# A change to a kernel

A Trainium2 kernel in raw Bass. Each change is traced through the code before it is run; then its result is given, and at the end why.

## The inputs

From the reference program:

~~~python
D_MODEL = 1024
BATCH = 1
SEQ = 256
DEPTH = 2
DEC_BATCH = 8
DEC_SEQ = 1
PAST_LEN = 2048
PAGE_SIZE = 128
POOL_WIDTH = D_MODEL // 2
LRU_WIDTH = D_MODEL - POOL_WIDTH
MIX_WIDTH = POOL_WIDTH + LRU_WIDTH
IN_WIDTH = POOL_WIDTH + 2 * LRU_WIDTH
POOL_WINDOWS = (2, 4, 8, 16)
N_POOL_GROUPS = len(POOL_WINDOWS)
POOL_GROUP_DIM = POOL_WIDTH // N_POOL_GROUPS
POOL_BUF = max(POOL_WINDOWS) - 1
N_LRU_HEADS = 8
LRU_HEAD_DIM = LRU_WIDTH // N_LRU_HEADS
CONV_WIDTH = 4
LRU_C = 8.0
D_FF = 128 * int(round(8 * D_MODEL / 3 / 128))
N_MOD = 9
ALPHA = (2 * DEPTH) ** 0.25
BETA = (8 * DEPTH) ** -0.25
LN_EPS = 1e-5
kernel_name = "hybrid_pool_rglru_macaron_deepnorm_step"
_drawn_inputs = setup_inputs
def setup_inputs(seed: int = 0) -> dict:
    key = jax.random.key(seed)
    ks = jax.random.split(key, 32)
    f32 = jnp.float32
    n = lambda k, s, sc: jax.random.normal(k, s, f32) * sc
    u = jax.random.uniform(ks[20], (DEPTH, LRU_WIDTH), f32, 0.9, 0.999)
    s = u ** (1.0 / LRU_C)
    lam = jnp.log(s) - jnp.log1p(-s)
    return {
        "x_prompt": n(ks[0], (BATCH, SEQ, D_MODEL), 1.0),
        "x_sample": n(ks[1], (DEC_BATCH, DEC_SEQ, D_MODEL), 1.0),
        "state_pool": n(ks[2], (DEPTH, DEC_BATCH, POOL_BUF, POOL_WIDTH), 1.0),
        "state_conv": n(ks[3], (DEPTH, DEC_BATCH, CONV_WIDTH - 1, LRU_WIDTH), 1.0),
        "state_rglru": n(ks[4], (DEPTH, DEC_BATCH, LRU_WIDTH), 0.5),
        "c_prompt": n(ks[5], (BATCH, D_MODEL), 1.0),
        "c_sample": n(ks[6], (DEC_BATCH, D_MODEL), 1.0),
        "w_ada": n(ks[7], (DEPTH, D_MODEL, N_MOD * D_MODEL), 0.1 * D_MODEL ** -0.5),
        "b_ada": n(ks[8], (DEPTH, N_MOD * D_MODEL), 0.01),
        "ffn1_wgu": n(ks[9], (DEPTH, D_MODEL, 2 * D_FF), D_MODEL ** -0.5),
        "ffn1_wdown": n(ks[10], (DEPTH, D_FF, D_MODEL), BETA * D_FF ** -0.5),
        "w_in": n(ks[11], (DEPTH, D_MODEL, IN_WIDTH), D_MODEL ** -0.5),
        "w_out": n(ks[12], (DEPTH, MIX_WIDTH, D_MODEL), BETA * MIX_WIDTH ** -0.5),
        "w_pool": n(ks[13], (DEPTH, N_POOL_GROUPS, POOL_GROUP_DIM, POOL_GROUP_DIM), POOL_GROUP_DIM ** -0.5),
        "pool_scale": 1.0 + n(ks[14], (DEPTH, POOL_WIDTH), 0.1),
        "conv_w": n(ks[15], (DEPTH, CONV_WIDTH, LRU_WIDTH), CONV_WIDTH ** -0.5),
        "conv_b": n(ks[16], (DEPTH, LRU_WIDTH), 0.01),
        "w_rg_a": n(ks[17], (DEPTH, N_LRU_HEADS, LRU_HEAD_DIM, LRU_HEAD_DIM), LRU_HEAD_DIM ** -0.5),
        "b_rg_a": n(ks[18], (DEPTH, LRU_WIDTH), 0.01),
        "w_rg_x": n(ks[19], (DEPTH, N_LRU_HEADS, LRU_HEAD_DIM, LRU_HEAD_DIM), LRU_HEAD_DIM ** -0.5),
        "b_rg_x": n(ks[21], (DEPTH, LRU_WIDTH), 0.01),
        "lru_lambda": lam,
        "ffn2_wgu": n(ks[22], (DEPTH, D_MODEL, 2 * D_FF), D_MODEL ** -0.5),
        "ffn2_wdown": n(ks[23], (DEPTH, D_FF, D_MODEL), BETA * D_FF ** -0.5),
        "ln_g": 1.0 + n(ks[24], (DEPTH, 3, D_MODEL), 0.02),
        "ln_b": n(ks[25], (DEPTH, 3, D_MODEL), 0.02),
    }
def setup_inputs(seed=0):
    import zlib
    import numpy as np
    out = dict(_drawn_inputs(seed))
    spreads = {}
    factors = {'b_rg_a': 26.194, 'b_rg_x': 8.0}
    for name, (base, spread) in spreads.items():
        noise = np.random.default_rng([zlib.crc32(name.encode()), seed]).standard_normal(out[name].shape)
        drawn = base * np.exp(spread * noise) if base else spread * noise
        out[name] = __import__('jax').numpy.asarray(drawn.astype(out[name].dtype))
    for name, factor in factors.items():
        out[name] = (out[name] * factor).astype(out[name].dtype)
    return out
~~~

## The kernel

This version passes the check below. Parts that the changes do not touch are left out, as marked.

~~~python
from contextlib import ExitStack
import concourse.bass as bass
from concourse import mybir
from concourse.alu_op_type import AluOpType as ALU
ACT = mybir.ActivationFunctionType
F32 = mybir.dt.float32
F32R = mybir.dt.float32r
AX_X = mybir.AxisListType.X
P = 128
SLOTS = 3
ADA_SLOTS = 4
WINDOWS = (2, 4, 8, 16)
VECTOR_STEPS = 174
class Own:
    def __init__(self, eng, sem):
        self.eng, self.sem, self.base, self.n = eng, sem, 0, 0
    def did(self, ins):
        ins.then_inc(self.sem, 1)
        self.n += 1
    def wait(self):
        self.eng.wait_ge(self.sem, self.base + self.n)
    def then(self, ins):
        self.did(ins)
        self.wait()
def trunk(nc: bass.Bass, x_prompt, x_sample, state_pool, state_conv, state_rglru, c_prompt, c_sample,
# ... lines 26 to 29 left out
    TP = x_prompt.shape[1]
    B = x_sample.shape[0]
    T = TP + B
    DT = D // P
    FT = ffn1_wdown.shape[1] // P
    WT = pool_scale.shape[1] // P
    BUF = state_pool.shape[2]
    CW = conv_w.shape[1]
# ... lines 38 to 43 left out
    assert (TP, DT, FT, WT, CW, HD, BUF) == (256, 8, 21, 4, 4, 64, 15)
    UP_UNITS, DOWN_UNITS, IN_UNITS, OUT_UNITS = FT, 12, 6, 6
    UNITS = 2 * (UP_UNITS + DOWN_UNITS) + IN_UNITS + OUT_UNITS
    UP = (0, UP_UNITS + DOWN_UNITS + IN_UNITS + OUT_UNITS)
    DOWN = (UP[0] + UP_UNITS, UP[1] + UP_UNITS)
    IN = DOWN[0] + DOWN_UNITS
# ... lines 50 to 56 stand in the diff
    N_PARAM = 17
    with ExitStack() as ctx:
        def sb(name, shape, dt=F32, c=ctx):
            return c.enter_context(nc.sbuf_tensor(name, shape, dt))
# ... lines 61 to 68 left out
        m_hi = sb("m_hi", [P, DT, T], F32R)
        m_lo = sb("m_lo", [P, DT, T], F32R)
# ... lines 71 to 73 left out
        with ExitStack() as c2:
            win_a = sb("win_a", [P, WT, BUF + T], c=c2)
            win_b = sb("win_b", [P, WT, BUF + T], c=c2)
            up = sb("up", [P, WT, BUF + T], c=c2)
            ul = sb("ul", [P, WT, CW - 1 + T], c=c2)
            xc = sb("xc", [P, WT, T], c=c2)
            rg = sb("rg", [P, WT, T], c=c2)
            ig = sb("ig", [P, WT, T], c=c2)
            av = sb("av", [P, WT, T], c=c2)
            tt = sb("tt", [P, WT, T], c=c2)
# ... lines 84 to 94 left out
        zsum = sb("zsum", [P, T])
# ... lines 96 to 106 left out
        inv_head = sb("inv_head", [P, WT, 16])
# ... lines 108 to 114 left out
        us = sb("us", [P, WT, B, BUF + 1])
        uls = sb("uls", [P, WT, B, CW])
        prod = sb("prod", [P, WT, B, CW])
        small = sb("small", [P, WT, B])
        h0 = sb("h0", [P, WT, B])
        wp = sb("wp", [P, WT, P])
        wg = sb("wg", [P, 2, WT, P])
# ... lines 122 to 127 stand in the diff
        pscT, cbT, baT, bxT, lamT = (qT[:, WT * i:WT * (i + 1)] for i in (0, 5, 6, 7, 8))
        cwT = qT[:, WT:5 * WT].rearrange("p (k m) -> p k m", k=CW)
        c8, nc8 = sp[:, 0], sp[:, 1]
# ... lines 131 to 139 left out
        units_done = sem("units_done")
        gate_read = sem("gate_read")
        up_read = sem("up_read")
        pair_read = sem("pair_read")
# ... lines 144 to 149 left out
        m_hi_done = sem("m_hi_done")
        m_ready = sem("m_ready")
# ... lines 152 to 163 left out
        x_ready = sem("x_ready")
        coef_ready = sem("coef_ready")
        sample_full = sem("sample_full")
        in_read = sem("in_read")
        gates_read = sem("gates_read")
        gelu_done = sem("gelu_done")
        xc_ready = sem("xc_ready")
        gate_mm = sem("gate_mm")
        sig_done = sem("sig_done")
        pooled_ready = sem("pooled_ready")
        pool_mm = sem("pool_mm")
        ypool_done = sem("ypool_done")
        decay_done = sem("decay_done")
        ratio_ready = sem("ratio_ready")
        root_done = sem("root_done")
        ylru_done = sem("ylru_done")
        scan_done = sem("scan_done")
        out_read = sem("out_read")
# ... lines 182 to 192 left out
        vector_steps = sem("vector_steps")
# ... lines 194 to 201 left out
        def _(sync):
            with sync.Fori(0, DEPTH) as l:
                def slot_free(unit):
                    sync.wait_ge(lo_split, l * UNITS + unit + 1)
                def load_unit(unit, slot, halves):
                    slot_free(unit)
                    for dst, src in halves:
                        sync.dma_start(dst, src).then_inc(w_landed[slot], 16)
                def tiles(slot, c):
# ... lines 211 to 214 left out
                def load_down(f, pair, third, unit):
                    dst, src = tiles(third, 2 * P), down_view[f][l, third, pair]
                    load_unit(unit, third, [(dst[:, 0:4], src[:, 0:4]), (dst[:, 4:7], src[:, 4:7])])
                def load_ada(v):
                    for c in range(CHUNKS):
                        sync.wait_ge(ada_used, l * (NMOD * CHUNKS) + (v * CHUNKS + c + 1))
                        sync.dma_start(ada_raw[:, c], ada_view[l, v, c]).then_inc(ada_landed[c], 16)
# ... lines 222 to 235 left out
                load_ada(G1)
                load_downs(0, 0, 2)
                load_ada(S2)
# ... lines 239 to 262 stand in the diff
            sync.dma_start(y_prompt.rearrange("o (a p) d -> p (o a) d", p=P), y_rows).then_inc(y_stored, 16)
            sync.dma_start(y_sample.rearrange("b o d -> (b o) d"), ys_rows[:]).then_inc(y_stored, 16)
            sync.wait_ge(y_stored, 32)
        @block.gpsimd
        def _(pool):
# ... lines 268 to 271 left out
            pool.memset(wg[:], 0.0).then_inc(consts, 1)
            for g, w in enumerate(WINDOWS):
                pool.memset(inv_head[:, g, w - 1:16], 1.0 / w).then_inc(consts, 1)
                for t in range(w - 1):
                    pool.memset(inv_head[:, g, t:t + 1], 1.0 / (t + 1)).then_inc(consts, 1)
# ... lines 277 to 284 left out
            with pool.Fori(0, DEPTH) as l:
                def load(dst, src):
                    pool.dma_start(dst, src).then_inc(param_landed, 16)
# ... lines 288 to 304 left out
                pool.dma_start(pool_sample[l, :, 0:BUF - 1], state_pool[l, :, 1:BUF]).then_inc(stored, 16)
                pool.dma_start(conv_sample[l, :, 0:CW - 2], state_conv[l, :, 1:CW - 1]).then_inc(stored, 16)
                for i, (g, b) in enumerate(((last_ln[:, 0], last_ln[:, 1]), (ln_gT[:, 0], ln_bT[:, 0]),
# ... lines 308 to 311 left out
                    for m in range(DT):
                        pool.wait_ge(normed, l * (3 * DT) + (i * DT + m + 1))
                        pool.tensor_tensor(x[:, m], z[:, m], wide(g), ALU.mult).then_inc(x_scaled, 1)
                    for m in range(DT):
                        pool.wait_ge(x_scaled, l * (3 * DT) + (i * DT + m + 1))
                        pool.tensor_tensor(x[:, m], x[:, m], wide(b), ALU.add).then_inc(x_ready, 1)
                pool.wait_ge(rows_ready, (l + 1) * 3)
                for dst, a, b in ((pool_prompt[l, 0], 0, BUF), (pool_sample[l, :, BUF - 1], BUF, BUF + B),
# ... lines 320 to 322 left out
                    pool.dma_start(dst, s_rows[a:b, :]).then_inc(stored, 16)
                pool.wait_ge(stored, (l + 1) * (8 * 16))
        @block.tensor
        def _(pe):
            def transpose_rows(out, rows):
                return pe.transpose(out, rows, ident[0:rows.shape[0], 0:rows.shape[0]])
            pe.wait_ge(consts, 6 + WT + sum(w - 1 for w in WINDOWS))
# ... lines 330 to 334 left out
            for m in range(DT):
# ... lines 336 to 340 left out
                transpose_rows(b[:, TP:T], xs_rows[:, m * P:(m + 1) * P]).then_inc(init_out, 1)
            pe.wait_ge(init_read, 1)
            pe.wait_ge(normed, DT)
            def layer(l):
                def unit_ready(unit):
                    pe.wait_ge(lo_split, l * UNITS + unit + (1 + SLOTS))
# ... lines 347 to 352 left out
                def ada_part(v, h):
                    if h == 0:
                        pe.wait_ge(mod_read, l * NMOD + (v + 1))
                    for c in (2 * h, 2 * h + 1):
                        pe.wait_ge(ada_landed[c], (l * NMOD + (v + 1)) * 16)
                    pe.wait_ge(part_ready, l * (NMOD * HALVES) + (v * HALVES + h + 1))
                    for k in range(DT):
                        for g in range(4):
                            c, a = 2 * h + g // 2, P * (g % 2)
                            mm = pe.matmul(bank[ADA_PART[h]][32 * g:32 * g + 32, 0:P], cT[:, k, :],
                                           ada_raw[:, c, k, a:a + P], start=k == 0, stop=k == DT - 1,
                                           tile_position=(0, 32 * g))
                            if k == DT - 1 and g % 2:
                                mm.then_inc(ada_used, 1)
                def ada_turn(v, h):
                    pe.wait_ge(part_ready, l * (NMOD * HALVES) + (v * HALVES + h + 3))
# ... lines 369 to 379 stand in the diff
                def variance(i):
                    for m in range(DT):
                        if m % 2 == 0:
# ... lines 383 to 395 stand in the diff
                    for third in range(3):
                        unit_ready(half * 6 + (DOWN[f] + 3 * pair + third))
                        pe.wait_ge(h_ready, l * (2 * FT) + (f * FT + 7 * (third + 1) + 1))
                        if third == 0:
                            pe.wait_ge(up_read, l * (2 * FT) + (f * FT + FT - 2 + pair + 3))
                            pe.wait_ge(pair_read, l * 8 + half * 2 + (f * 4 + pair + 1))
# ... lines 402 to 406 left out
                        mm.then_inc(units_done, 1)
                def feed_forward(f, vectors):
                    with pe.Fori(0, UP_UNITS // SLOTS) as r:
                        for j in range(SLOTS):
# ... lines 411 to 417 left out
                            for k in range(DT):
                                if j == 0:
                                    inputs_ready(f * (2 * DT + 2), k)
                                mm = product(bank[2 * j][:, 0:T], *weight(j, k), m_hi[:, k], m_lo[:, k],
                                             k == 0, k == DT - 1)
                            mm.then_inc(gate_done, 1)
                            pe.wait_ge(up_read, turn)
                            for k in range(DT):
# ... lines 426 to 432 stand in the diff
                            if pair == 1:
                                ada(vectors[1])
                    else:
                        with pe.Fori(0, 2) as half:
                            for pair in range(2):
# ... lines 438 to 440 left out
                for m in range(WT):
                    transpose_rows(bank[0][:, m * 120:(m + 1) * 120], s_rows[0:B * BUF, m * P:(m + 1) * P])
                for m in range(WT):
                    transpose_rows(bank[1][:, m * 32:(m + 1) * 32], r_rows[:, m * P:(m + 1) * P])
                transpose_rows(bank[1][:, 128:248], p_rows[0:120, :])
# ... lines 446 to 456 stand in the diff
                                inputs_ready(DT, k)
# ... lines 458 to 480 stand in the diff
                    if i % 3 == 0:
                        inputs_ready(2 * DT, kh)
                    for m in range(n):
                        for k in range(4):
                            mm = product(bank[m0 + m][:, 0:T], *weight(i % SLOTS, k * n + m),
                                         m_hi[:, 4 * kh + k], m_lo[:, 4 * kh + k],
                                         kh == 0 and k == 0, kh == 1 and k == 3)
                    mm.then_inc(units_done, 1)
                def turn_rows():
                    for b, src, a, n in ((2, up, TP, BUF + B), (3, ul, TP, CW - 1 + B), (4, hs, TP - 1, 1 + B)):
# ... lines 491 to 498 stand in the diff
                variance(2)
            with pe.Fori(0, DEPTH) as l:
                layer(l)
            for m in range(DT):
# ... lines 503 to 508 left out
                pe.transpose(b[0:B, TP:TP + P], x[:, m, TP:T], ident[:]).then_inc(fin_out, 1)
        @block.scalar
        def _(act):
# ... lines 512 to 517 left out
            def layer(l):
                def split(unit, rounds, slot):
                    act.wait_ge(w_landed[slot], (l * ROUNDS + rounds + 1) * 32)
                    act.wait_ge(units_done, l * UNITS + unit + 1)
                    act.activation(w_hi[:, slot], raw[:, slot], ACT.Copy).then_inc(hi_split, 1)
                def split_at(unit):
                    split(unit, unit // SLOTS, unit % SLOTS)
                def ada_copy(v, halves=(0, 1)):
                    for h in halves:
                        act.wait_ge(ada_used, l * (NMOD * CHUNKS) + (v * CHUNKS + 2 * h + 2 + ADA_SLOTS))
                        act.activation(part[:, h], bank[ADA_PART[h]][:, 0:P], ACT.Copy).then_inc(part_ready, 1)
                def norm(i, v):
                    act.activation(spare[:], eps[:], ACT.Sqrt)
                    if v is not None:
                        ada_copy(v, (0,))
                    for g in range(DT // 2):
                        act.wait_ge(centred, l * (3 * DT // 2) + (i * DT // 2 + g + 1))
                        act.activation(sq[:, 2 * g:2 * g + 2], z[:, 2 * g:2 * g + 2], ACT.Square).then_inc(squared, 1)
                    if v is not None:
                        ada_copy(v, (1,))
                    act.wait_ge(stat_out, l * 6 + (2 * i + 2))
                    act.activation(rstd[:], bank[VAR][:, 0:T], ACT.Sqrt, bias=eps[:]).then_inc(std_ready, 1)
                def modulate(i):
                    first = (0, DT, 2 * DT + 2)[i]
                    act.wait_ge(coef_ready, l * 3 + (i + 1))
                    for m in range(DT + 1):
                        if m < DT:
                            act.wait_ge(normed, l * (3 * DT) + (i * DT + m + 1))
                            act.activation(sq[:, m, 0:TP], z[:, m, 0:TP], ACT.Identity, scale=coef[:, 0, m, 0:1],
                                           bias=coef[:, 1, m, 0:1]).then_inc(m_full, 1)
                        if m == 0:
                            act.wait_ge(sample_full, l * 3 + (i + 1))
                        else:
                            act.wait_ge(m_full, l * (3 * DT) + (i * DT + m))
                            act.activation(m_hi[:, m - 1], sq[:, m - 1], ACT.Copy).then_inc(m_hi_done, 1)
                def feed_forward(f, vectors):
                    with act.Fori(0, UP_UNITS // SLOTS) as r:
                        for j in range(SLOTS):
# ... lines 556 to 561 left out
                            act.activation(h_hi[:, r * SLOTS + j], h_full[:], ACT.Copy).then_inc(h_hi_done, 1)
                    ada_copy(vectors[0])
                    for i in range(DOWN_UNITS - (2 if f else 0)):
                        split_at(DOWN[f] + i + 2)
                        if i == 1 and f == 0:
                            act.wait_ge(lam_ready, l + 1)
                            act.activation(sp[:, 4], sp[:, 3], ACT.Exp).then_inc(lam_exp, 1)
# ... lines 569 to 571 left out
                ada_copy(S1)
                ada_copy(SC1)
                modulate(0)
                split_at(1)
                feed_forward(0, [G1, S2])
# ... lines 577 to 583 stand in the diff
                        for j in range(2):
# ... lines 585 to 615 stand in the diff
                modulate(2)
                feed_forward(1, [G3])
                norm(2, None)
# ... lines 619 to 621 left out
        def _(dve):
# ... lines 623 to 634 left out
            def layer(l):
                own.base, own.n = l * VECTOR_STEPS + prologue, 0
                def split(unit, slot):
                    dve.wait_ge(hi_split, l * UNITS + unit + 1)
                    dve.tensor_tensor(w_lo[:, slot], raw[:, slot], w_hi[:, slot].bitcast(F32), ALU.subtract)\
                       .then_inc(lo_split, 1)
                def finish_vector(v):
                    dve.wait_ge(mod_out, l * NMOD + (v + 1))
                    turned = bank[ADA_OUT][:, P:3 * P].rearrange("p (m c) -> p m c", c=32)[:, :, 0:C]
                    dve.tensor_tensor(mod[:, v], turned, bias_mod[:, v].unsqueeze(2).broadcast_to([P, DT, C]), ALU.add)\
                       .then_inc(mod_read, 1)
                    if v in (SC1, SC2, SC3):
                        dve.wait_ge(mod_read, l * NMOD + (v + 2))
                        own.did(dve.tensor_scalar(mod[:, v], mod[:, v], 1.0, None, ALU.add))
                    if v in (G1, G2, G3):
                        factor = (1.0 if v == G2 else 0.5) / ALPHA
                        dve.wait_ge(mod_read, l * NMOD + (v + 2))
                        own.did(dve.tensor_scalar(mod[:, v], mod[:, v], factor, factor, ALU.mult, ALU.add))
                def coefficients(shift, scale, g, b):
                    own.wait()
                    g, b = (a.unsqueeze(2).broadcast_to([P, DT, C]) for a in (g, b))
                    own.then(dve.tensor_tensor(coef[:, 1], mod[:, scale], b, ALU.mult))
                    own.did(dve.tensor_tensor(coef[:, 1], coef[:, 1], mod[:, shift], ALU.add))
                    dve.tensor_tensor(coef[:, 0], mod[:, scale], g, ALU.mult).then_inc(coef_ready, 1)
                def modulate_samples(i):
                    dve.wait_ge(coef_ready, l * 3 + (i + 1))
                    own.then(dve.tensor_tensor(sq[:, :, TP:T], z[:, :, TP:T], coef[:, 0, :, 1:C], ALU.mult))
                    dve.tensor_tensor(sq[:, :, TP:T], sq[:, :, TP:T], coef[:, 1, :, 1:C], ALU.add)\
                       .then_inc(sample_full, 1)
                def split_input(i):
                    for m in range(DT):
# ... lines 666 to 672 stand in the diff
                        own.did(dve.scalar_tensor_tensor(z[:, m, 0:TP], bank[b][:, 0:TP], mod[:, gate, m, 0:1],
                                                         x[:, m, 0:TP], ALU.mult, ALU.add))
                        o = dve.tensor_tensor(z[:, m, TP:T], bank[b][:, TP:T], mod[:, gate, m, 1:C], ALU.mult)
                        if (m, b) != tiles[-1]:
                            own.did(o)
                    o.then_inc(read[0], 1)
                    dve.wait_ge(*read)
                    m0, n = tiles[0][0], len(tiles)
# ... lines 681 to 705 stand in the diff
                    for m in range(DT):
                        dve.tensor_tensor(z[:, m, 0:TP], z[:, m, 0:TP], rstd[:, 0:TP], ALU.mult).then_inc(normed, 1)
                        if m == 1 and scale is not None:
                            modulate_samples(i + 1)
                def negative_lambda():
                    own.did(dve.tensor_scalar(sp[:, 2], lamT, -1.0, None, ALU.mult))
                    own.wait()
# ... lines 713 to 729 left out
                def feed_forward(f, gate, between):
                    with dve.Fori(0, UP_UNITS // SLOTS) as r:
                        for j in range(SLOTS):
# ... lines 733 to 735 left out
                            dve.wait_ge(units_done, l * UNITS + r * SLOTS + (UP[f] + j + 1 + SLOTS))
# ... lines 737 to 741 left out
                            dve.tensor_tensor(h_lo[:, r * SLOTS + j], h_full[:],
                                              h_hi[:, r * SLOTS + j].bitcast(F32), ALU.subtract)\
                               .then_inc(h_ready, 1)
# ... lines 745 to 751 stand in the diff
                        if i == 3 and f == 0:
                            softplus()
                        if i == 5 and len(between) > 1:
                            finish_vector(between[1])
                        if i % 3 == 2:
# ... lines 757 to 763 stand in the diff
                own.did(dve.tensor_copy(qT[:], bank[1][:, 248:284]))
                turned = bank[1][:, 0:WT * 32].rearrange("p (m r) -> p m r", r=32)
                for m in range(WT):
                    own.did(dve.tensor_copy(uls[:, m, :, 0:CW - 1],
                                            turned[:, m, 0:B * (CW - 1)].rearrange("p (b t) -> p b t", b=B)))
                dve.tensor_copy(h0[:], turned[:, :, 24:24 + B]).then_inc(prep_read, 1)
# ... lines 770 to 779 left out
                coefficients(S1, SC1, last_ln[:, 0], last_ln[:, 1])
                modulate_samples(0)
                split_input(0)
                dve.wait_ge(x_ready, l * (3 * DT) + DT)
                own.did(dve.tensor_copy(last_ln[:, 0], ln_gT[:, 2]))
# ... lines 785 to 876 stand in the diff
                norm(2)
                assert own.n == VECTOR_STEPS, own.n
            with dve.Fori(0, DEPTH) as l:
# ... lines 880 to 886 left out
            for m in range(DT):
                dve.wait_ge(fin_out, m + 1)
                dve.tensor_copy(y_rows[:, :, m * P:(m + 1) * P], bank[m % 2][:, 0:TP].rearrange("p (a d) -> p a d", a=2))
                dve.tensor_copy(ys_rows[:, m * P:(m + 1) * P], bank[m % 2][0:B, TP:TP + P]).then_inc(fin_read, 1)
# ... lines 891 to 914 left out
~~~

## The check

Each version is built for the chip and then run in the instruction-level simulator with its race detector on. The run must end, and the outputs must be finite and agree with the reference within bounds. A version can fail by a data race, a semaphore race, a deadlock, NaN or inf, wrong values, a read of memory that it has not written, or a refusal by the build. The simulator fills memory that was never written with NaN and refuses most reads of bytes that still belong to an earlier tile. The race detector takes semaphore waits and drains, with what follows from them, as order. Queue order serves between TensorE's matmuls and transposes, except in the row-tile case below; on another engine it does not order a compute instruction's write after an earlier compute instruction's read, whatever the distance. It also counts as data races, when nothing orders them, two engines on one PSUM bank and 32-partition quadrant, reads included; two matmuls from different row tiles of one tiling mode into one bank and quadrant; and two Pool instructions in which different Q7 cores both read or both write the same 16 partitions, the cores being counted from each operand's start partition. A wait on an engine's compute instruction covers its earlier compute instructions. Most reads of SBUF or PSUM bytes last written under another tensor's name are refused, padding included.

## Change 1, to the kernel above

~~~diff
--- before.py
+++ after.py
@@ -50,7 +50,7 @@
     OUT = IN + IN_UNITS
     ROUNDS = UNITS // SLOTS
     assert UNITS % SLOTS == 0
-    OUT_PLAN = [(m, n, kh) for kh in range(2) for m, n in ((0, 3), (3, 3), (6, 2))]
+    OUT_PLAN = [(0, 2, 0), (2, 3, 0), (5, 3, 0), (5, 3, 1), (2, 3, 1), (0, 2, 1)]
     S1, SC1, G1, S2, SC2, G2, S3, SC3, G3 = range(NMOD)
     CHUNKS = 4
     HALVES = 2
@@ -122,6 +122,7 @@
         bank = [ctx.enter_context(nc.psum_tensor(f"bank{i}", [P, 512], F32)) for i in range(8)]
         ADA_PART, ADA_OUT = (6, 7), 6
         MEAN, VAR = 4, 5
+        GATE_BANKS = (2, 3, 4, 5, 0, 1, 2, 3)
         bias_mod = pT[:, 0:NMOD * DT].rearrange("p (v m) -> p v m", v=NMOD)
         ln_gT = pT[:, NMOD * DT:NMOD * DT + 3 * DT].rearrange("p (v m) -> p v m", v=3)
         ln_bT = pT[:, NMOD * DT + 3 * DT:NMOD * DT + 6 * DT].rearrange("p (v m) -> p v m", v=3)
@@ -239,24 +240,24 @@
                 load_downs(0, 2)
                 load_ada(SC2)
                 for i in range(IN_UNITS):
+                    if i == 3:
+                        load_ada(G2)
                     dst = tiles(i % SLOTS, 2 * P)
                     load_unit(IN + i, i % SLOTS, [(dst[:, 4 * k:4 * k + 4], in_view[l, i, :, 4 * k:4 * k + 4])
                                                   for k in range(2)])
-                    if i == 2:
-                        load_ada(G2)
                 for i, (m, n, kh) in enumerate(OUT_PLAN):
+                    if i == 3:
+                        load_ada(S3)
                     dst = raw[:, i % SLOTS, 0:4 * n * P].rearrange("p (k c) -> p k c", c=n * P)
                     load_unit(OUT + i, i % SLOTS,
                               [(dst[:, 2 * k:2 * k + 2],
                                 out_view[l, :, 4 * kh + 2 * k:4 * kh + 2 * k + 2, m * P:(m + n) * P])
                                for k in range(2)])
-                    if i == 0:
-                        load_ada(S3)
                 for j in range(SLOTS):
                     load_gate_up(1, j, UP[1] + j, j)
                 load_ada(SC3)
+                load_ada(G3)
                 load_gate_up_rest(1)
-                load_ada(G3)
                 load_downs(1)
             sync.wait_ge(fin_read, DT)
             y_rows = z[:].rearrange("p m t -> p (m t)")[:, 0:2 * D].rearrange("p (a d) -> p a d", a=2)
@@ -369,11 +370,13 @@
                     mm = pe.transpose(bank[ADA_OUT][:, (h + 1) * P:(h + 2) * P], part[:, h], ident[:])
                     if h:
                         mm.then_inc(mod_out, 1)
-                def ada(v):
-                    ada_part(v, 0)
+                def ada_rest(v):
                     ada_part(v, 1)
                     ada_turn(v, 0)
                     ada_turn(v, 1)
+                def ada(v):
+                    ada_part(v, 0)
+                    ada_rest(v)
                 def mean(i):
                     pe.wait_ge(sums_ready, l * 3 + (i + 1))
                     pe.matmul(bank[MEAN][:, 0:T], mean_w[:], zsum[:], start=True, stop=True).then_inc(stat_out, 1)
@@ -383,13 +386,12 @@
                             pe.wait_ge(squared, l * (3 * DT // 2) + (i * DT // 2 + m // 2 + 1))
                         mm = pe.matmul(bank[VAR][:, 0:T], mean_w[:], sq[:, m], start=m == 0, stop=m == DT - 1)
                     mm.then_inc(stat_out, 1)
-                def norm_beside(i, v):
+                def norm_beside(i, v, after):
                     ada_part(v, 0)
                     mean(i)
-                    ada_part(v, 1)
+                    ada_rest(v)
                     variance(i)
-                    ada_turn(v, 0)
-                    ada_turn(v, 1)
+                    ada_part(after, 0)
                 def inputs_ready(first, k):
                     pe.wait_ge(m_ready, l * (3 * DT + 2) + (first + k + 1))
                 def down_pair(f, half, pair):
@@ -426,7 +428,10 @@
                                 mm = product(bank[2 * j + 1][:, 0:T], *weight(j, DT + k), m_hi[:, k], m_lo[:, k],
                                              k == 0, k == DT - 1)
                             mm.then_inc(units_done, 1)
-                    ada(vectors[0])
+                    if f:
+                        ada_rest(vectors[0])
+                    else:
+                        ada(vectors[0])
                     if len(vectors) > 1:
                         for pair in range(4):
                             down_pair(f, pair // 2, pair % 2)
@@ -446,11 +451,23 @@
                 transpose_rows(bank[1][:, 248:284], q_rows[0:36, :]).then_inc(prep_out, 1)
                 ada(SC1)
                 feed_forward(0, [G1, S2])
-                norm_beside(0, SC2)
+                norm_beside(0, SC2, G2)
+                def recurrence_gates():
+                    pe.wait_ge(xc_ready, l + 1)
+                    pe.wait_ge(in_read, l * 4 + 4)
+                    for i, b in enumerate(GATE_BANKS):
+                        if i >= 6:
+                            pe.wait_ge(sig_done, l * (2 * WT) + i - 5)
+                        pe.matmul(bank[b][:, 0:T], wg[:, i // WT, i % WT, :], xc[:, i % WT, :],
+                                  start=True, stop=True).then_inc(gate_mm, 1)
                 for u in range(IN_UNITS):
+                    if u == 4:
+                        ada_rest(G2)
+                        recurrence_gates()
+                        pe.wait_ge(sig_done, (l + 1) * (2 * WT))
                     unit_ready(IN + u)
-                    if u >= 3:
-                        pe.wait_ge(in_read, l * 4 + (u - 2))
+                    if u == 3:
+                        pe.wait_ge(in_read, l * 4 + 1)
                     for i in range(2):
                         for k in range(DT):
                             if u == 0 and i == 0:
@@ -458,23 +475,15 @@
                             mm = product(bank[2 * (u % 3) + i][:, 0:T], *weight(u % SLOTS, 2 * k + i),
                                          m_hi[:, k], m_lo[:, k], k == 0, k == DT - 1)
                     mm.then_inc(units_done, 1)
-                ada(G2)
-                pe.wait_ge(xc_ready, l + 1)
-                pe.wait_ge(in_read, l * 4 + 4)
-                pe.wait_ge(gates_read, l * 2 + 2)
-                gate_bank = (0, 1, 2, 3, 4, 5, 0, 1)
-                for i in range(2 * WT):
-                    if i >= 6:
-                        pe.wait_ge(sig_done, l * (2 * WT) + i - 5)
-                    pe.matmul(bank[gate_bank[i]][:, 0:T], wg[:, i // WT, i % WT, :], xc[:, i % WT, :],
-                              start=True, stop=True).then_inc(gate_mm, 1)
                 pe.wait_ge(pooled_ready, l + 1)
                 for g in range(WT):
-                    pe.wait_ge(sig_done, l * (2 * WT) + 3 + g)
-                    pe.matmul(bank[2 + g][:, 0:T], wp[:, g, :], z[:, g, :], start=True, stop=True)\
+                    if g == 2:
+                        pe.wait_ge(gates_read, l * 2 + 1)
+                    pe.matmul(bank[g][:, 0:T], wp[:, g, :], z[:, g, :], start=True, stop=True)\
                       .then_inc(pool_mm, 1)
                 ada(S3)
                 pe.wait_ge(ypool_done, l * WT + WT)
+                pe.wait_ge(gates_read, l * 2 + 2)
                 pe.wait_ge(mod_read, l * NMOD + (S3 + 2))
                 for i, (m0, n, kh) in enumerate(OUT_PLAN):
                     unit_ready(OUT + i)
@@ -491,8 +500,8 @@
                         for m in range(WT):
                             t = pe.transpose(bank[b][0:n, m * P:(m + 1) * P], src[:, m, a:a + n], ident[:])
                         t.then_inc(rows_out, 1)
-                pe.wait_ge(out_read, l * 3 + 3)
-                norm_beside(1, SC3)
+                pe.wait_ge(out_read, l * 3 + 1)
+                norm_beside(1, SC3, G3)
                 turn_rows()
                 feed_forward(1, [G3])
                 mean(2)
@@ -577,7 +586,26 @@
                 norm(0, SC2)
                 modulate(1)
                 for i in range(IN_UNITS):
+                    if i == 4:
+                        ada_copy(G2)
+                        for n, gb in enumerate(GATE_BANKS):
+                            act.wait_ge(gate_mm, l * (2 * WT) + n + 1)
+                            dst, b = ((rg, baT), (ig, bxT))[n // WT]
+                            m = n % WT
+                            act.activation(dst[:, m], bank[gb][:, 0:T], ACT.Sigmoid,
+                                           bias=b[:, m:m + 1]).then_inc(sig_done, 1)
                     split_at(IN + i + 2)
+                    if i == 4:
+                        act.wait_ge(sig_done, (l + 1) * (2 * WT))
+                        for m in range(WT):
+                            act.activation(tt[:, m], rg[:, m], ACT.Tanh, scale=c8[:, m:m + 1])\
+                               .then_inc(decay_done, 1)
+                        for m in range(WT):
+                            act.activation(av[:, m], rg[:, m], ACT.Exp, scale=nc8[:, m:m + 1])\
+                               .then_inc(decay_done, 1)
+                    if i == 5:
+                        act.wait_ge(ratio_ready, l + 1)
+                        act.activation(rg[:], tt[:], ACT.Sqrt).then_inc(root_done, 1)
                     if i >= 4:
                         act.wait_ge(x_ready, l * (3 * DT) + 2 * DT)
                         act.wait_ge(units_done, l * UNITS + IN + i + 1 + SLOTS)
@@ -585,31 +613,18 @@
                             o = act.activation(z[:, WT + 2 * (i - 4) + j], bank[2 * (i % 3) + j][:, 0:T],
                                                ACT.Copy)
                         o.then_inc(gates_read, 1)
-                ada_copy(G2)
-                for i in range(2 * WT):
-                    act.wait_ge(gate_mm, l * (2 * WT) + i + 1)
-                    dst, b = ((rg, baT), (ig, bxT))[i // WT]
-                    m = i % WT
-                    act.activation(dst[:, m], bank[(0, 1, 2, 3, 4, 5, 0, 1)[i]][:, 0:T], ACT.Sigmoid,
-                                   bias=b[:, m:m + 1]).then_inc(sig_done, 1)
                 for g in range(WT):
                     act.wait_ge(pool_mm, l * WT + g + 1)
-                    act.activation(z[:, g], bank[2 + g][:, 0:T], ACT.Copy, scale=pscT[:, g:g + 1])\
+                    act.activation(z[:, g], bank[g][:, 0:T], ACT.Copy, scale=pscT[:, g:g + 1])\
                        .then_inc(ypool_done, 1)
                 act.wait_ge(ypool_done, (l + 1) * WT)
                 act.activation(m_hi[:, 0:WT], z[:, 0:WT], ACT.Copy).then_inc(m_hi_done, 1)
-                ada_copy(S3)
-                act.wait_ge(sig_done, (l + 1) * (2 * WT))
-                for m in range(WT):
-                    act.activation(tt[:, m], rg[:, m], ACT.Tanh, scale=c8[:, m:m + 1]).then_inc(decay_done, 1)
-                for m in range(WT):
-                    act.activation(av[:, m], rg[:, m], ACT.Exp, scale=nc8[:, m:m + 1]).then_inc(decay_done, 1)
-                act.wait_ge(ratio_ready, l + 1)
-                act.activation(rg[:], tt[:], ACT.Sqrt).then_inc(root_done, 1)
                 act.wait_ge(gates_read, l * 2 + 2)
                 act.activation(z[:, WT:], z[:, WT:], ACT.Gelu_apprx_tanh).then_inc(gelu_done, 1)
+                ada_copy(S3, (0,))
                 act.wait_ge(ylru_done, l + 1)
                 act.activation(m_hi[:, WT:], z[:, WT:], ACT.Copy).then_inc(m_hi_done, 1)
+                ada_copy(S3, (1,))
                 for i in range(OUT_UNITS):
                     split_at(OUT + i + 2)
                 norm(1, SC3)
@@ -666,7 +681,7 @@
                         dve.wait_ge(m_hi_done, l * (3 * DT + 2) + (m + 1 + (0, DT, 2 * DT + 2)[i]))
                         dve.tensor_tensor(m_lo[:, m], sq[:, m], m_hi[:, m].bitcast(F32), ALU.subtract)\
                            .then_inc(m_ready, 1)
-                def residual(tiles, gate, read):
+                def residual(tiles, gate, read, first, last):
                     own.wait()
                     for m, b in tiles:
                         dve.wait_ge(x_ready, l * (3 * DT) + ({G1: 0, G2: DT, G3: 2 * DT}[gate] + m + 1))
@@ -681,25 +696,27 @@
                     own.then(dve.tensor_tensor(z[:, m0:m0 + n, TP:T], z[:, m0:m0 + n, TP:T],
                                                x[:, m0:m0 + n, TP:T], ALU.add))
                     for m, _ in tiles:
-                        if m == 0:
-                            own.then(dve.tensor_copy(zsum[:], z[:, 0]))
-                        elif m < DT - 1:
+                        if m == first:
+                            own.then(dve.tensor_copy(zsum[:], z[:, m]))
+                        elif m != last:
                             own.then(dve.tensor_tensor(zsum[:], zsum[:], z[:, m], ALU.add))
                         else:
                             dve.tensor_tensor(zsum[:], zsum[:], z[:, m], ALU.add).then_inc(sums_ready, 1)
-                def norm(i, shift=None, scale=None):
+                def norm(i, shift=None, scale=None, unit=None):
                     dve.wait_ge(stat_out, l * 6 + (2 * i + 1))
                     for g in range(DT // 2):
                         a = 2 * g
                         dve.tensor_tensor(z[:, a:a + 2], z[:, a:a + 2],
                                           bank[MEAN][:, 0:T].unsqueeze(1).broadcast_to([P, 2, T]),
                                           ALU.subtract).then_inc(centred, 1)
+                    if unit is not None:
+                        split(unit, unit % SLOTS)
+                    if scale is not None:
+                        finish_vector(scale)
+                        coefficients(shift, scale, ln_gT[:, i], ln_bT[:, i])
                     dve.wait_ge(centred, (l * 3 + (i + 1)) * (DT // 2))
                     dve.wait_ge(std_ready, l * 3 + (i + 1))
                     own.did(dve.reciprocal(rstd[:], rstd[:]))
-                    if scale is not None:
-                        finish_vector(scale)
-                        coefficients(shift, scale, ln_gT[:, i], ln_bT[:, i])
                     own.wait()
                     own.then(dve.tensor_tensor(z[:, :, TP:T], z[:, :, TP:T],
                                                rstd[:, TP:T].unsqueeze(1).broadcast_to([P, DT, B]), ALU.mult))
@@ -745,7 +762,7 @@
                     finish_vector(between[0])
                     for i in range(DOWN_UNITS):
                         n = DOWN[f] + i + 2
-                        if n < UNITS:
+                        if n < UNITS and i < DOWN_UNITS - 1:
                             split(n, n % SLOTS)
                         if i == 0 and f == 0:
                             negative_lambda()
@@ -757,7 +774,7 @@
                             pair = i // 3
                             dve.wait_ge(units_done, l * UNITS + (DOWN[f] + i + 1 + SLOTS))
                             residual([(2 * pair + i, 2 * (pair % 2) + i) for i in range(2)], gate,
-                                     (pair_read, l * 8 + (f * 4 + pair + 1 + 2)))
+                                     (pair_read, l * 8 + (f * 4 + pair + 1 + 2)), 0, DT - 1)
                 split(0, 0)
                 dve.wait_ge(prep_out, l + 1)
                 own.did(dve.tensor_copy(pT[:], bank[1][:, 128:248]))
@@ -785,92 +802,101 @@
                 own.did(dve.tensor_copy(last_ln[:, 1], ln_bT[:, 2]))
                 split(1, 1)
                 feed_forward(0, G1, [G1, S2])
-                norm(0, S2, SC2)
+                norm(0, S2, SC2, IN + 1)
                 split_input(1)
                 own.did(dve.memset(up[:, :, 0:BUF], 0.0))
                 own.did(dve.memset(ul[:, :, 0:CW - 1], 0.0))
-                for i in range(IN_UNITS - 1):
+                def convolve():
+                    for m in range(WT):
+                        own.did(dve.tensor_scalar(xc[:, m, 0:TP], ul[:, m, 0:TP], cwT[:, 0, m:m + 1], cbT[:, m:m + 1],
+                                                  ALU.mult, ALU.add))
+                    own.did(dve.tensor_copy(uls[:, :, :, CW - 1], ul[:, :, CW - 1 + TP:]))
+                    own.wait()
+                    for k in range(1, CW):
+                        for m in range(WT):
+                            own.did(dve.scalar_tensor_tensor(xc[:, m, 0:TP], ul[:, m, k:k + TP], cwT[:, k, m:m + 1],
+                                                             xc[:, m, 0:TP], ALU.mult, ALU.add))
+                        own.wait()
+                    taps = cwT.rearrange("p k m -> p m k").unsqueeze(2).broadcast_to([P, WT, B, CW])
+                    own.then(dve.tensor_tensor(prod[:], uls[:], taps, ALU.mult))
+                    own.then(dve.tensor_reduce(small[:], prod[:], AX_X, ALU.add))
+                    dve.tensor_tensor(xc[:, :, TP:T], small[:], cbT.unsqueeze(2).broadcast_to([P, WT, B]), ALU.add)\
+                       .then_inc(xc_ready, 1)
+                def windows():
+                    dve.wait_ge(x_ready, l * (3 * DT) + 2 * DT)
+                    own.then(dve.tensor_tensor(win_a[:, :, 1:TP + BUF], up[:, :, 1:TP + BUF], up[:, :, 0:TP + BUF - 1],
+                                               ALU.add))
+                    for g, (dst, src) in ((1, (win_b, win_a)), (2, (win_a, win_b)), (3, (win_b, win_a))):
+                        w = WINDOWS[g]
+                        own.then(dve.tensor_tensor(dst[:, g:WT, w - 1:TP + BUF], src[:, g:WT, w - 1:TP + BUF],
+                                                   src[:, g:WT, w // 2 - 1:TP + BUF - w // 2], ALU.add))
+                    own.did(dve.tensor_copy(us[:, :, :, BUF], up[:, :, BUF + TP:]))
+                    for g, w in enumerate(WINDOWS):
+                        own.did(dve.scalar_tensor_tensor(z[:, g, 0:TP], (win_a, win_b)[g % 2][:, g, BUF:BUF + TP], 1.0 / w,
+                                                         up[:, g, BUF:BUF + TP], ALU.mult, ALU.subtract))
+                    own.wait()
+                    for g, w in enumerate(WINDOWS):
+                        own.did(dve.tensor_tensor(z[:, g, 0:16], (win_a, win_b)[g % 2][:, g, BUF:BUF + 16],
+                                                  inv_head[:, g], ALU.mult))
+                        own.did(dve.tensor_reduce(small[:, g], us[:, g, :, BUF + 1 - w:BUF + 1], AX_X, ALU.add))
+                    own.wait()
+                    own.did(dve.tensor_tensor(z[:, 0:WT, 0:16], z[:, 0:WT, 0:16], up[:, :, BUF:BUF + 16], ALU.subtract))
+                    for g, w in enumerate(WINDOWS):
+                        o = dve.scalar_tensor_tensor(z[:, g, TP:T], small[:, g], 1.0 / w, us[:, g, :, BUF],
+                                                     ALU.mult, ALU.subtract)
+                        if g < WT - 1:
+                            own.did(o)
+                    o.then_inc(pooled_ready, 1)
+                for i in range(4):
                     split(IN + i + 2, (IN + i + 2) % SLOTS)
-                    if i < 4:
-                        dve.wait_ge(units_done, l * UNITS + (IN + i + 1 + SLOTS))
-                        dst, pad = ((up, BUF), (ul, CW - 1))[i // 2]
-                        m = 2 * (i % 2)
-                        own.did(dve.tensor_copy(dst[:, m, pad:pad + T], bank[2 * (i % 3)][:, 0:T]))
-                        dve.tensor_copy(dst[:, m + 1, pad:pad + T], bank[2 * (i % 3) + 1][:, 0:T])\
-                           .then_inc(in_read, 1)
+                    dve.wait_ge(units_done, l * UNITS + (IN + i + 1 + SLOTS))
+                    dst, pad = ((up, BUF), (ul, CW - 1))[i // 2]
+                    m = 2 * (i % 2)
+                    own.did(dve.tensor_copy(dst[:, m, pad:pad + T], bank[2 * (i % 3)][:, 0:T]))
+                    dve.tensor_copy(dst[:, m + 1, pad:pad + T], bank[2 * (i % 3) + 1][:, 0:T])\
+                       .then_inc(in_read, 1)
+                    if i == 2:
+                        own.wait()
+                        dve.wait_ge(in_read, l * 4 + 3)
+                        windows()
                 dve.wait_ge(in_read, l * 4 + 4)
-                for m in range(WT):
-                    own.did(dve.tensor_scalar(xc[:, m, 0:TP], ul[:, m, 0:TP], cwT[:, 0, m:m + 1], cbT[:, m:m + 1],
-                                              ALU.mult, ALU.add))
-                own.did(dve.tensor_copy(uls[:, :, :, CW - 1], ul[:, :, CW - 1 + TP:]))
-                own.wait()
-                for k in range(1, CW):
-                    for m in range(WT):
-                        own.did(dve.scalar_tensor_tensor(xc[:, m, 0:TP], ul[:, m, k:k + TP], cwT[:, k, m:m + 1],
-                                                         xc[:, m, 0:TP], ALU.mult, ALU.add))
-                    own.wait()
-                taps = cwT.rearrange("p k m -> p m k").unsqueeze(2).broadcast_to([P, WT, B, CW])
-                own.then(dve.tensor_tensor(prod[:], uls[:], taps, ALU.mult))
-                own.then(dve.tensor_reduce(small[:], prod[:], AX_X, ALU.add))
-                dve.tensor_tensor(xc[:, :, TP:T], small[:], cbT.unsqueeze(2).broadcast_to([P, WT, B]), ALU.add)\
-                   .then_inc(xc_ready, 1)
-                split(OUT + 1, (OUT + 1) % SLOTS)
+                convolve()
                 finish_vector(G2)
-                dve.wait_ge(x_ready, l * (3 * DT) + 2 * DT)
-                own.then(dve.tensor_tensor(win_a[:, :, 1:TP + BUF], up[:, :, 1:TP + BUF], up[:, :, 0:TP + BUF - 1],
-                                           ALU.add))
-                for g, (dst, src) in ((1, (win_b, win_a)), (2, (win_a, win_b)), (3, (win_b, win_a))):
-                    w = WINDOWS[g]
-                    own.then(dve.tensor_tensor(dst[:, g:WT, w - 1:TP + BUF], src[:, g:WT, w - 1:TP + BUF],
-                                               src[:, g:WT, w // 2 - 1:TP + BUF - w // 2], ALU.add))
-                own.did(dve.tensor_copy(us[:, :, :, BUF], up[:, :, BUF + TP:]))
-                for g, w in enumerate(WINDOWS):
-                    own.did(dve.scalar_tensor_tensor(z[:, g, 0:TP], (win_a, win_b)[g % 2][:, g, BUF:BUF + TP], 1.0 / w,
-                                                     up[:, g, BUF:BUF + TP], ALU.mult, ALU.subtract))
-                own.wait()
-                for g, w in enumerate(WINDOWS):
-                    own.did(dve.tensor_tensor(z[:, g, 0:16], (win_a, win_b)[g % 2][:, g, BUF:BUF + 16],
-                                              inv_head[:, g], ALU.mult))
-                    own.did(dve.tensor_reduce(small[:, g], us[:, g, :, BUF + 1 - w:BUF + 1], AX_X, ALU.add))
-                own.wait()
-                own.did(dve.tensor_tensor(z[:, 0:WT, 0:16], z[:, 0:WT, 0:16], up[:, :, BUF:BUF + 16], ALU.subtract))
-                for g, w in enumerate(WINDOWS):
-                    o = dve.scalar_tensor_tensor(z[:, g, TP:T], small[:, g], 1.0 / w, us[:, g, :, BUF],
-                                                 ALU.mult, ALU.subtract)
-                    if g < WT - 1:
-                        own.did(o)
-                o.then_inc(pooled_ready, 1)
                 dve.wait_ge(sig_done, (l + 1) * (2 * WT))
                 own.did(dve.tensor_tensor(ig[:], ig[:], xc[:], ALU.mult))
-                dve.wait_ge(m_hi_done, l * (3 * DT + 2) + (2 * DT + 1))
-                dve.tensor_tensor(m_lo[:, 0:WT], z[:, 0:WT], m_hi[:, 0:WT].bitcast(F32), ALU.subtract)\
-                   .then_inc(m_ready, 1)
-                finish_vector(S3)
+                split(OUT, OUT % SLOTS)
                 dve.wait_ge(decay_done, (l + 1) * (2 * WT))
                 own.then(dve.tensor_tensor(rg[:], av[:], av[:], ALU.mult))
                 dve.scalar_tensor_tensor(tt[:], rg[:], 1.0, tt[:], ALU.add, ALU.mult).then_inc(ratio_ready, 1)
                 own.did(dve.tensor_tensor(hs[:, :, TP:T], av[:, :, TP:T], h0[:], ALU.mult))
+                split(OUT + 1, (OUT + 1) % SLOTS)
                 dve.wait_ge(root_done, l + 1)
                 own.then(dve.tensor_tensor(ig[:], ig[:], rg[:], ALU.mult))
                 for m in range(WT):
                     own.did(dve.tensor_tensor_scan(hs[:, m, 0:TP], av[:, m, 0:TP], ig[:, m, 0:TP], 0.0,
                                                    ALU.mult, ALU.add))
                 own.then(dve.tensor_tensor(hs[:, :, TP:T], hs[:, :, TP:T], ig[:, :, TP:T], ALU.add))
+                own.wait()
+                dve.wait_ge(m_hi_done, l * (3 * DT + 2) + (2 * DT + 1))
+                dve.tensor_tensor(m_lo[:, 0:WT], z[:, 0:WT], m_hi[:, 0:WT].bitcast(F32), ALU.subtract)\
+                   .then_inc(m_ready, 1)
                 dve.wait_ge(gelu_done, l + 1)
                 dve.tensor_tensor(z[:, WT:], z[:, WT:], hs[:], ALU.mult).then_inc(ylru_done, 1)
                 dve.wait_ge(m_hi_done, l * (3 * DT + 2) + (2 * DT + 2))
                 dve.tensor_tensor(m_lo[:, WT:], z[:, WT:], m_hi[:, WT:].bitcast(F32), ALU.subtract)\
                    .then_inc(m_ready, 1)
+                finish_vector(S3)
                 for i, (m0, n, kh) in enumerate(OUT_PLAN):
-                    split(OUT + i + 2, (OUT + i + 2) % SLOTS)
                     if kh:
                         dve.wait_ge(units_done, l * UNITS + (OUT + i + 1 + SLOTS))
-                        residual([(m, m) for m in range(m0, m0 + n)], G2, (out_read, l * 3 + (i - 2)))
+                        residual([(m, m) for m in range(m0, m0 + n)], G2, (out_read, l * 3 + (i - 2)), 5, 1)
+                    if i < OUT_UNITS - 1:
+                        split(OUT + i + 2, (OUT + i + 2) % SLOTS)
                 def turn_rows():
                     for i, (b, n) in enumerate(((2, BUF + B), (3, CW - 1 + B), (4, 1 + B))):
                         dve.wait_ge(rows_out, l * 3 + i + 1)
                         dve.tensor_copy(s_rows[32 * i:32 * i + n, :], bank[b][0:n, :]).then_inc(rows_ready, 1)
-                norm(1, S3, SC3)
+                norm(1, S3, SC3, UP[1] + 1)
                 split_input(2)
                 turn_rows()
                 feed_forward(1, G3, [G3])
~~~

### Trace

1. Hunks in order.
 - `OUT_PLAN`: the OUT tiles are regrouped; tiles 5,6,7 finish first.
 - `GATE_BANKS` = (2,3,4,5,0,1,2,3): PSUM banks of the gate products.
 - sync: `load_ada(G2)` stays between IN+2 and IN+3; `load_ada(S3)` goes from after OUT+0 to before OUT+3; `load_ada(G3)` goes before `load_gate_up_rest(1)`.
 - PE: `ada` is split; `norm_beside` ends with half 0 of the next vector (bank 6); gates run before IN unit 4; pool products go to banks 0..3; the `out_read` wait drops to 1.
 - ACT: sigmoids, tanh, exp and sqrt move inside the IN loop; S3 copies are separated.
 - DVE: `residual` gets `first`/`last`; `norm` splits a unit and finishes its vector early; `windows` precedes `convolve`; splits and `finish_vector(S3)` move.

2. Does `assert own.n == VECTOR_STEPS` (174) still hold? `convolve` and `windows` hold the same `own` calls as the deleted lines. `norm` only reorders. Over eight OUT tiles, `zsum` makes one `own.then` copy, six `own.then` adds and one `sums_ready`, as before. Residual groups are 3,3,2 instead of 3,3,2. Added `own.wait()` calls count nothing. The total stays 174.

3. Weight units: IN=33, OUT=39, UP[1]=45, all multiples of 3. `unit_ready` wants `unit+4`, so `lo_split` carries an offset of 3, and `slot_free(unit)` means that unit-3 is split. DVE in the first feed-forward now splits to i=10, giving DOWN+12=IN. `norm(0)` gives IN+1; the loop i=0..3 gives IN+2..IN+5; then OUT, OUT+1, and i=0..4 of the OUT loop gives OUT+2..OUT+6=UP[1]; `norm(1)` gives UP[1]+1. The second feed-forward skips only n>=78 anyway. Every unit is split once, in order.

4. Could a moved split deadlock? In `norm(0)` IN+1 needs ACT's `hi_split`, issued at i=11 of the ACT down loop, before ACT's `norm`. Its `units_done` wait is for IN-2. For OUT, ACT splits at i=4 after the sigmoids, needing IN+3; DVE asks after `sig_done`. For OUT+1, ACT splits at i=5, needing IN+4, before its wait on `ratio_ready`; DVE increments `ratio_ready` before asking. No cycle. In the OUT loop at i=3, DVE waits for OUT+3, whose split was made at i=1; OUT+5 is split afterwards, when PE needs it.

5. `norm_beside(0, SC2, G2)`. ACT copies half 0, squares, then copies half 1. PE does part 0, mean, part 1, turn 0, and turn 1 (which needs the half 1 copy, hence the squares, hence `centred`). Mean is already issued, and DVE subtracts before `finish_vector(scale)`. So `mod_out` arrives without variance, and variance follows with all squares. Then `ada_part(G2, 0)` waits `mod_read >= 9l+6`, which is SC2's increment (`v+2`, v=4). Bank 6 is therefore read by DVE before it is overwritten. Does G2's data arrive? Sync needs only the split of IN-1 for IN+2 and SC2's `ada_used`. Yes.

6. Early `coefficients` in `norm`: does it overwrite `coef` while ACT still reads it? `split_input` waited on `m_hi_done` for every tile of the previous modulate, so those ACT instructions are over. `sq` is not touched until `modulate_samples`, after `std_ready`, after variance.

7. Gates. Units 0..3 use banks 0/1, 2/3, 4/5, 0/1; u=3 waits `in_read` 4l+1, covering banks 0/1. At u=4, `in_read` 4l+4 frees all six. Products i=0..5 use 2,3,4,5,0,1. i=6 reuses bank 2 after `sig_done` 8l+1, and i=7 bank 3 after 8l+2: exactly their sigmoids. PE then waits for all eight before unit 4 writes 2/3 and unit 5 writes 4/5. ACT reads banks from the same tuple.

8. Does this gate wait cycle? PE waits `xc_ready`; DVE needs units IN+2 and IN+3 and splits of IN+4, IN+5. ACT provides those at i=2,3, needing units IN+1 and IN+2. `ada_rest(G2)` needs ACT's copies at i==4, ahead of the sigmoids and not dependent on DVE's `xc_ready`. It closes.

9. Pool products: banks 0,1 had their sigmoids read; banks 2,3 wait `gates_read` 2l+1, which is ACT's copy of unit 4. Banks 4,5 are held until `gates_read` 2l+2, waited before OUT. ACT reads `bank[g]`, matching. Banks 6,7 in OUT wait on `mod_read` S3+2. S3's second turn waited on both copies.

10. `windows` before `convolve`: both use `small`. The last windows instruction reads `small[:, 3]` and signals `pooled_ready`, not `own`; does `tensor_reduce(small...)` overtake it? Queue order does not order that on DVE. However, the i==3 copy increments `in_read` later, and DVE waits `in_read` 4l+4 before `convolve`; that wait covers its earlier instructions. `up` is complete after i=1, and `own.wait()` plus `in_read` 4l+3 covers its pads and copies. z is free because `x_ready` covers Pool and `m_hi_done` covers ACT.

11. ACT recurrence: tanh and exp wait for `sig_done` 8; DVE overwrites `rg` only after `decay_done` 8; sqrt writes `rg` after `ratio_ready`; DVE uses it after `root_done`. `xc` is safe for `ig*xc`, since `sig_done` implies `xc_ready`. `c8` was written before `xc_ready` on DVE.

12. m_hi and m_lo: ACT overwrites `m_hi[:,0:WT]` after `ypool_done`, hence after pool products, hence after IN matmuls, which start and complete in program order according to the Trainium skill's TensorE page. `m_lo` follows `m_hi_done`. OUT i=0 and i=3 wait 2DT+1 and 2DT+2; the plan keeps kh=0 first three. Each bank opens with `start` at kh=0,k=0.

13. S3: half 0 is copied after gelu, half 1 after `ylru_done`. DVE reaches `ylru_done` without S3, and `finish_vector(S3)` now comes after. PE sits in `ada(S3)`, which DVE's scan does not need. No cycle. Sync loads S3 after OUT+2, needing only IN+5's split and G2's use.

14. Is `out_read` 3l+1 too weak? The first residual covers i=3, tiles 5,6,7, so banks 5,6,7 are read. `ada_part(SC3,0)` uses bank 6 and half 1 bank 7. Mean uses bank 4, but after `sums_ready`, the last tile's add, which follows all three residuals. `turn_rows` uses 2,3,4 after variance, whose `squared` wait implies MEAN was read. It closes. Writes of z in `residual` follow `m_lo`'s reads through `units_done` of OUT+3, which waited `m_ready`.

15. G3 half 0 stays in bank 6 through the second feed-forward, whose products use banks 0..5. ACT copies it afterwards; `ada_rest(G3)` completes it. `mod_read` 9l+9 is SC3's. Sync's G3 load waits SC3's use, which needs only UP[1]..UP[1]+2, already issued. Left-out lines inside the feed-forward order `turn_rows`' bank reads; the relative DVE order of UP+1's split, `split_input` and `turn_rows` is unchanged.

16. No step leaves a fault. The riskiest new access is the reuse of `small` by `convolve`, closed by `dve.wait_ge(in_read, l * 4 + 4)`; next is bank 6 after the weakened `out_read`, closed by the tile order 5,6,7 first. Arithmetic changes only the `zsum` order. The forecast is a pass.

Verdict before the run: it passes the check (chance of passing: 85 in 100).

### Result

The version passed the check.

## Why change 1 passed

A near version failed with a data race:

~~~text
RaceCondition: Single-core race (core 0)
READ(up) without proper synchronization with prior op WRITE(up) which is DVE instruction #200, but this READ is only synchronized with DVE instructions through #199.
Prior Instruction I-5476 : DVE TensorCopy wait:S[units_done]>=R[DVE_tmp_5473] out=[dt.float32@up_set+15:[[1116, 128], [1, 264]]] in=[dt.float32@bank0_set:[[512, 128], [1, 264]]]  update:S[vector_steps]++1
[cut]
~~~

From that version to this one:

~~~diff
--- before.py
+++ after.py
@@ -857,4 +857,6 @@
                        .then_inc(in_read, 1)
                     if i == 2:
+                        own.wait()
+                        dve.wait_ge(in_read, l * 4 + 3)
                         windows()
                 dve.wait_ge(in_read, l * 4 + 4)
~~~

The pooling block was moved ahead of the convolution, into the loop at `if i == 2`. Its first instruction, the `win_a` add, reads `up`, which the same engine has just filled from PSUM.

In the old order `dve.wait_ge(in_read, l * 4 + 4)` stood before both blocks and covered those copies. Here the added `own.wait()` and `dve.wait_ge(in_read, l * 4 + 3)` do so. The first waits for the counted copies, the last being trip 2's copy into `ul`. The second waits for that trip's other copy. Since a wait covers earlier instructions, either one should cover all of `up` (each alone not run).

The near version lacks both lines. Its message names the write: a TensorCopy from `bank0` to `up` at offset 15, 264 wide, updating `vector_steps`. That is the trip 0 copy with m = 0. The read is likely the `win_a` add; the message does not name its instruction. It was synchronized only through #199, and the write is #200.

In this check a read on VectorE after the same engine's write needs a wait or an explicit drain, as the message shows for this pair, and the Trainium skill's VectorE page says that the DRAIN after every op does not make it safe.

On a chip. No chip run of this version is shown, and a pass in the simulator leaves that open.

The trace in hindsight. The forecast was right. Step 10 decided it: "`own.wait()` plus `in_read` 4l+3 covers its pads and copies" is the protection whose absence the near version's run reports as a race. Step 16 ranked the reuse of `small` as the riskiest access instead; that one is also closed, by the later `in_read` wait.

Step 11's statement that `c8` was written before `xc_ready` rests on the body of `softplus`, which is left out. Step 15 names left-out lines for the bank reads in the second feed-forward. The pass settles both for the simulator, along with the deadlock doubts of steps 4, 8 and 13.

To carry over. When a block on VectorE is moved ahead of a semaphore wait that stood before it, check that each tile it reads from that engine's own recent writes is covered by a wait at the new place, since queue order does not make the read safe.
